# A change to a kernel

A Trainium2 kernel in Tile for eight cores. Each change is traced through the code before it is run; then its result is given, and at the end why.

## The inputs

From the reference program:

~~~python
D_MODEL = 1024
BATCH = 1
SEQ = 1024
DEPTH = 1
GRID_W = 64
CTX_LEN = 256
MIX_WIDTH = D_MODEL
FOURIER_HEAD_DIM = 64
FOURIER_WIDTH = MIX_WIDTH // 4
FOURIER_HEADS = FOURIER_WIDTH // FOURIER_HEAD_DIM
SSD_WIDTH = MIX_WIDTH - FOURIER_WIDTH
SSD_HEAD_DIM = 64
SSD_HEADS = SSD_WIDTH // SSD_HEAD_DIM
SSD_GROUPS = 4
SSD_STATE = 128
GROUP_STATE = SSD_GROUPS * SSD_STATE
CONV_WIDTH = 3
CHUNK = 128
D_FF = 2816
N_MOD = 9
MACARON_WEIGHT = 0.5
EPS = 1e-6
CONV_DIM = GROUP_STATE + SSD_WIDTH + GROUP_STATE
PROJ_WIDTH = FOURIER_WIDTH + SSD_WIDTH + CONV_DIM + 2 * SSD_HEADS
kernel_name = 'hybrid_fourier_ssd_dit_layer'
_drawn_inputs = setup_float32
def setup_float32(seed: int = 0) -> dict:
    key = jax.random.key(0)
    ks = iter(jax.random.split(key, 32))
    f32 = jnp.float32
    L = DEPTH
    def normal(shape, scale=1.0):
        return scale * jax.random.normal(next(ks), shape, f32)
    def gain(shape):
        return 1.0 + 0.1 * jax.random.normal(next(ks), shape, f32)
    d = {}
    d['x'] = normal((BATCH, SEQ, D_MODEL))
    d['c'] = normal((BATCH, D_MODEL))
    d['ctx'] = normal((BATCH, CTX_LEN, D_MODEL))
    d['c_ctx'] = normal((D_MODEL,))
    d['ada_w'] = normal((L, D_MODEL, N_MOD * D_MODEL), D_MODEL ** -0.5)
    d['ada_b'] = normal((L, N_MOD * D_MODEL), 0.02)
    d['ffn1_norm_pre'] = gain((L, D_MODEL))
    d['ffn1_norm_post'] = gain((L, D_MODEL))
    d['ffn1_w_gate'] = normal((L, D_MODEL, D_FF), D_MODEL ** -0.5)
    d['ffn1_w_up'] = normal((L, D_MODEL, D_FF), D_MODEL ** -0.5)
    d['ffn1_w_down'] = normal((L, D_FF, D_MODEL), D_FF ** -0.5)
    d['mix_norm_pre'] = gain((L, D_MODEL))
    d['mix_norm_post'] = gain((L, D_MODEL))
    d['w_in'] = normal((L, D_MODEL, PROJ_WIDTH), D_MODEL ** -0.5)
    d['fourier_w'] = normal((L, FOURIER_HEADS, FOURIER_HEAD_DIM, FOURIER_HEAD_DIM), FOURIER_HEAD_DIM ** -0.5)
    d['conv_w'] = normal((L, CONV_WIDTH, CONV_DIM), CONV_WIDTH ** -0.5)
    d['conv_b'] = normal((L, CONV_DIM), 0.02)
    dt_init = jnp.exp(jax.random.uniform(next(ks), (L, 2, SSD_HEADS), f32, math.log(1e-3), math.log(1e-1)))
    d['dt_bias'] = dt_init + jnp.log(-jnp.expm1(-dt_init))
    d['a_log'] = jnp.log(jax.random.uniform(next(ks), (L, 2, SSD_HEADS), f32, 1.0, 16.0))
    d['d_skip'] = gain((L, SSD_HEADS))
    d['ssd_norm'] = gain((L, SSD_WIDTH))
    d['w_out'] = normal((L, MIX_WIDTH, D_MODEL), MIX_WIDTH ** -0.5)
    d['ffn2_norm_pre'] = gain((L, D_MODEL))
    d['ffn2_norm_post'] = gain((L, D_MODEL))
    d['ffn2_w_gate'] = normal((L, D_MODEL, D_FF), D_MODEL ** -0.5)
    d['ffn2_w_up'] = normal((L, D_MODEL, D_FF), D_MODEL ** -0.5)
    d['ffn2_w_down'] = normal((L, D_FF, D_MODEL), D_FF ** -0.5)
    return d
def setup_float32(seed=0):
    import zlib
    import numpy as np
    out = dict(_drawn_inputs(seed))
    spreads = {}
    factors = {'ctx': 4.456, 'c_ctx': 2.676, 'conv_b': 5.161, 'd_skip': 4.935}
    for name, (base, spread) in spreads.items():
        noise = np.random.default_rng([zlib.crc32(name.encode()), seed]).standard_normal(out[name].shape)
        drawn = base * np.exp(spread * noise) if base else spread * noise
        out[name] = jnp.asarray(drawn.astype(out[name].dtype))
    for name, factor in factors.items():
        out[name] = (out[name] * factor).astype(out[name].dtype)
    return out
def setup_inputs():
    return {k: jnp.asarray(v).astype(jnp.bfloat16) for k, v in setup_float32(0).items()}
~~~

## The kernel

This version passes the check below. Parts that the changes do not touch are left out, as marked.

~~~python
import contextlib
import numpy as np
import ml_dtypes
import concourse.bass as bass
from concourse import mybir
from concourse.libnrt import PhysicalAddress, get_dma_mask_from_physical, logical_to_physical_core_id
BF = mybir.dt.bfloat16
F32 = mybir.dt.float32
ACT = mybir.ActivationFunctionType
ALU = mybir.AluOpType
G8 = [list(range(8))]
ORD = {mybir.EngineType.PE, mybir.EngineType.Activation, mybir.EngineType.DVE, mybir.EngineType.SP}
NX = 130
NCX = 34
NT = NX + NCX
EPS = 1e-6
RING = 20
NEG = -1.0e9
def input_shard_spec():
    r8 = ("core_a", "core_b", "hbm")
    return {"ada_w": (None, r8, None), "c": (None, r8), "c_ctx": (r8,)}
def _to_rank0(arm):
    node = arm.node_id_4 & 1
    base = arm.logical - arm.logical % 8
    ps = arm.pa.phys
    assert logical_to_physical_core_id(arm.logical, node, trn_type="TRN2") == ps
    pd = logical_to_physical_core_id(base, node, trn_type="TRN2")
    mask = get_dma_mask_from_physical(ps, pd)
    return arm.logical % 8, PhysicalAddress.from_phys(pd), mask, bin(mask).count("1")
def _consts():
# ... lines 31 to 46 left out
    for r in range(8):
# ... lines 48 to 67 left out
        after, before = (gt, lt) if fwd else (lt, gt)
# ... lines 69 to 74 left out
        for mm in range(8):
            m[1, :, mm, :, mm] = 0.0
            for jj in range(8):
                src = range(jj) if fwd else range(jj + 1, 8)
                for ii in src:
                    m[0, ii, mm, jj, mm] = 0.0
# ... lines 81 to 85 left out
def kernel(tc, ins, outs):
# ... lines 87 to 100 left out
    ):
        _ms = es.enter_context(tc.manual_schedule(engines=ORD))
        def sb(shape, dt, name, bufs=1, tag=None):
            return ap_.tile(shape, dt, name=name, tag=tag or name, bufs=bufs)
        def ps(shape, name, dt=F32, tag=None, bufs=2):
            return pp.tile(shape, dt, name=name, tag=tag or name, bufs=bufs)
        rows = lambda ap: ap.rearrange("(r p) -> r p", p=128)
        cvec = cp.tile([128, 2], BF, name="cvec")
# ... lines 109 to 113 left out
        wg0, wu0 = (wpool.tile([128, 8, 256], BF, name="wgt", tag="wg", bufs=RING) for _ in range(2))
# ... lines 115 to 117 left out
        pc = cp.tile([128, 2156], BF, name="pc")
        nc.sync.dma_start(out=pc[:, 2048:2156], in_=d_pc[bass.ds(pid, 1), :, 2048:2156].rearrange("o p f -> p (o f)"))
        sh = cp.tile([128, 11 * 128], BF, name="sh")
# ... lines 121 to 127 left out
        v1 = cp.tile([80, 128], BF, name="v1")
        nc.sync.dma_start(out=v1[0:72, :], in_=rows(ins["ada_b"][0]))
        nc.sync.dma_start(out=v1[72:80, :], in_=rows(ins["ffn1_norm_pre"][0]))
        CT = pc[:, 0:2048].rearrange("p (i s l) -> p i s l", i=8, s=2)
        HM = pc[:, 2048:2052]
        SEL = pc[0:64, 2052:2088]
        SMASK = pc[:, 2088:2152]
        CMASK, E0, E1 = pc[:, 2152:2153], pc[0:2, 2153:2154], pc[0:2, 2154:2155]
        v3 = cp.tile([40, 128], BF, name="v3")
        v2 = cp.tile([62, 128], BF, name="v2")
        rowv = cp.tile([128, 1852], BF, name="rowv")
        nc.gpsimd.memset(rowv[:], 0.0)
        scn = cp.tile([16, 192], F32, name="scn")
        fw = cp.tile([128, 2, 128], BF, name="fw")
        nc.gpsimd.memset(fw[:], 0.0)
        def ada_load(t0, nt):
            dst = awx[:, 2048:6144] if t0 == 40 else awb[:, (t0 - 16) * 128:(t0 - 16 + nt) * 128]
            nc.sync.dma_start(out=dst, in_=ins["ada_w"][0][:, t0 * 128:(t0 + nt) * 128])
        late = []
        def small(o, i):
            late.append(lambda: nc.sync.dma_start(out=o, in_=i))
# ... lines 149 to 162 left out
        DEP = mybir.DependencyInfo(mybir.DependencyClass.Sync, mybir.DependencyReason.DATA)
        gate = []
        def stream(out_, in_, depth):
            ins_ = nc.sync.dma_start(out=out_, in_=in_)
            ins_ = getattr(ins_, "ins", ins_)
            if gate:
                tc.add_manual_dep(ins_, gate.pop(), DEP)
            if depth and len(chain) >= depth:
                tc.add_manual_dep(ins_, chain[-depth].name, DEP)
            chain.append(ins_)
        def load_cols(w, c0, width, depth=0):
            t = wpool.tile([128, 8, 256], BF, name="wgt", tag="wg", bufs=RING)
            stream(t[:, :, 0:width], w[:, c0:c0 + width].rearrange("(k p) n -> p k n", p=128), depth)
            return t
        def load_down(w, q, depth=0, blocks=((0, 8), (8, 8), (16, 6))):
            ts = {}
            for f0, n in blocks:
                t = wpool.tile([128, 8, 256], BF, name="wdt", tag="wg", bufs=RING)
                stream(t[:, 0:n, :], w[f0 * 128:(f0 + n) * 128, q * 256:(q + 1) * 256].rearrange("(k p) n -> p k n", p=128), depth)
                ts.update({f0 + k: t[:, k, :] for k in range(n)})
            return ts
        def load_ffn(pre, depth=0, hook=None):
            g, u = [], []
            for i in range(11):
                g.append(load_cols(ins[pre + "_w_gate"][0], i * 256, 256, depth) if i else wg0)
                if hook:
                    hook(2 * i)
                u.append(load_cols(ins[pre + "_w_up"][0], i * 256, 256, depth) if i else wu0)
                if hook:
                    hook(2 * i + 1)
# ... lines 193 to 198 left out
        sc = cp.tile([128, 2], BF, name="sc")
        nc.scalar.activation(sc[:], cvec[:], ACT.Silu)
        mhalf = cp.tile([128, 1], F32, name="mhalf")
        nc.vector.memset(mhalf[:], -0.5)
        onesb = cp.tile([128, 512], BF, name="onesb")
        nc.vector.memset(onesb[:], 1.0)
        ones = onesb[:, 0:128]
        onesm = cp.tile([128, 1], BF, name="onesm")
        nc.vector.memset(onesm[:], 1.0 / 1024.0)
        onesm2 = cp.tile([128, 1], BF, name="onesm2")
        nc.vector.memset(onesm2[:], 2.0 / 1024.0)
        mods = cp.tile([128, 72, 2], F32, name="mods")
        v1t = cp.tile([128, 128], F32, name="v1t")
        v2t = cp.tile([128, 62], F32, name="v2t")
        def ada_part(t0, nt, name, tag, pt=("s", 1)):
            pa = ps([128, 32, 2], "pa", tag=pt[0], bufs=pt[1])
            src = awb if t0 else awx
            t0 = t0 - 16 if t0 else 0
            for t in range(nt):
                nc.tensor.matmul(pa[:, t, :], lhsT=src[:, (t0 + t) * 128:(t0 + t + 1) * 128], rhs=sc[:],
                                 start=True, stop=True, skip_group_check=True)
            mine = cp.tile([128, 2 * nt], F32, name="mine" + name)
            mc = nc.vector.tensor_copy(mine[:], pa[:, 0:nt, :].rearrange("p t v -> p (t v)"))
            allp = sb([128, 8, 2 * nt], F32, "allp" + name, tag=tag)
            with tc.collective(replica_groups=G8, shared_outs=[allp[:]], sems=1) as cc:
                inc = cc.remote_dma_broadcast_einops(allp[:], mine[:], remote_sem=cc.sems[0], repeat="R p f -> S p R f")
                trig = cc.last_trigger
                cc.wait_inc(cc.sems[0], inc, acquire=[allp[:]])
            t0 = t0 + 16 if src is awb else 0
            mv = mods[:, t0:t0 + nt, :]
            def finish(between=None):
                nc.vector.tensor_reduce(out=mv.rearrange("p t v -> p (t v)"), in_=allp[:].rearrange("p r f -> p f r"), axis=mybir.AxisListType.X, op=ALU.add)
                if between:
                    between()
                nc.vector.tensor_tensor(mv, mv, v1t[:, t0:t0 + nt].unsqueeze(2).to_broadcast([128, nt, 2]), op=ALU.add)
            return finish, getattr(mc, "ins", mc)
        def scale_vec(mi, gi, name):
            t = cp.tile([128, 8, 2], F32, name=name)
            nc.vector.scalar_tensor_tensor(t[:], mods[:, mi * 8:mi * 8 + 8, :], 1.0,
                                           v1t[:, gi:gi + 8].unsqueeze(2).to_broadcast([128, 8, 2]),
                                           op0=ALU.add, op1=ALU.mult)
            return t
        def gate_vec(mi, gi, w, name):
            t = cp.tile([128, 8, 2], F32, name=name)
            nc.vector.scalar_tensor_tensor(t[:], mods[:, mi * 8:mi * 8 + 8, :], w,
                                           v1t[:, gi:gi + 8].unsqueeze(2).to_broadcast([128, 8, 2]),
                                           op0=ALU.mult, op1=ALU.mult)
            return t
        fin_a, trig_a = ada_part(0, 16, "a", "gy")
        def hook(i):
            if i == 1:
                gate.append(trig_a.name)
            elif i == 5:
                ada_load(16, 8)
            if i >= 2 and late:
                late.pop(0)()
# ... lines 255 to 260 left out
        nc.vector.scalar_tensor_tensor(junk2[:], xc[:], 1.0, xc[:], op0=ALU.mult, op1=ALU.mult, accum_out=ms0[0:64, 1:2])
        nc.vector.tensor_scalar(ms0[:], ms0[:], 1.0 / 1024.0, EPS, op0=ALU.mult, op1=ALU.add)
        ms0b = sb([128, 2], BF, "ms0b")
        nc.gpsimd.tensor_tensor(ms0b[:], ms0[:], mhalf[:, 0:1].to_broadcast([128, 2]), op=ALU.pow)
        XT = sb([128, 8, NT], BF, "XT", bufs=2, tag="X2")
# ... lines 266 to 285 left out
        def xn_mul(q):
            nc.vector.tensor_tensor(xn0[:, 2 * q:2 * q + 2, :], XT[:, 2 * q:2 * q + 2, :], rb0[:].unsqueeze(1).to_broadcast([128, 2, NT]), op=ALU.mult)
# ... lines 288 to 292 left out
        def ssq_mm(p, sq, k, n):
            m = n // 2
            for b in range(2):
                nc.tensor.matmul(p[0:m, b:b + 1], lhsT=sq[:, k, b * m:b * m + m], rhs=onesm[:],
                                 start=(k == 0 and b == 0), stop=(k == 7), skip_group_check=True)
        def affine_k(h, xn, k, A, bi, groups):
            g = None
            for (c0, c1, v) in groups:
                a, s_ = A[:, k, v:v + 1], mods[:, bi * 8 + k, v:v + 1]
                if v == 1 and k not in (3, 7):
                    g = nc.gpsimd.tensor_scalar(h[:, k, c0:c1], xn[:, k, c0:c1], a, s_, op0=ALU.mult, op1=ALU.add)
                    g = getattr(g, "ins", g)
                elif v == 0 and k % 2 == 0:
                    nc.scalar.activation(h[:, k, c0:c1], xn[:, k, c0:c1], ACT.Identity, scale=a, bias=s_)
                else:
                    nc.vector.tensor_scalar(h[:, k, c0:c1], xn[:, k, c0:c1], a, s_, op0=ALU.mult, op1=ALU.add)
            return g
        def warm(n):
            p = ps([128, 512], "warm", tag="d", bufs=3)
            for _ in range(n):
                nc.tensor.matmul(p[:], lhsT=onesb[:, 0:128], rhs=onesb[:], start=True, stop=True, skip_group_check=True)
        def post_pre(ydts, X, sX, Gt, A, bi, groups, fill):
# ... lines 315 to 319 left out
            def sums(k):
                for j, src in enumerate((sq[:, k, :], prods[:, 0, k, :], prods[:, 1, k, :])):
                    for b in range(2):
                        nc.tensor.matmul(p[0:m, 2 * j + b:2 * j + b + 1], lhsT=src[:, b * m:b * m + m], rhs=(onesm, onesm, onesm2)[j][:],
                                         start=(k == 0 and j == 0 and b == 0), stop=(k == 7), skip_group_check=True)
# ... lines 325 to 334 left out
            sums(7)
            warm(6)
            st6 = sb([82, 6], F32, "st6")
            r12 = sb([82, 4], F32, "r12")
            rb12 = sb([82, 4], BF, "rb12")
            ms = sb([82, 2], F32, "ms", bufs=2)
            nc.vector.tensor_scalar(ms[:], p[0:m, 0:2], EPS, None, op0=ALU.add)
            nc.vector.tensor_copy(st6[:], p[0:m, 0:6])
            nc.gpsimd.tensor_tensor(r12[:, 0:2], ms[:], mhalf[0:m, 0:1].to_broadcast([m, 2]), op=ALU.pow)
            nc.scalar.activation(rb12[:, 0:2], r12[:, 0:2], ACT.Copy)
            t1 = sb([82, 2], F32, "t1")
            for src, dst in ((st6[:, 4:6], t1), (sX, t1)):
                for b in range(2):
                    a_ = st6[:, 2 + b:3 + b] if dst is t1 and src is not sX else t1[:, b:b + 1]
                    nc.vector.scalar_tensor_tensor(t1[:, b:b + 1], a_, r12[:, b:b + 1], src[:, b:b + 1], op0=ALU.mult, op1=ALU.add)
            nc.vector.tensor_scalar(t1[:], t1[:], 0.0, EPS, op0=ALU.max, op1=ALU.add)
            nc.gpsimd.tensor_tensor(rb12[:, 2:4], t1[:], mhalf[0:m, 0:1].to_broadcast([m, 2]), op=ALU.pow)
            rbs = []
# ... lines 353 to 364 left out
            steps = {
                "y": lambda q: nc.vector.tensor_tensor(yg[:, s2[q], :], yg[:, s2[q], :], rbs[0], op=ALU.mult),
                "x": lambda q: nc.vector.tensor_tensor(X2[:, s2[q], :], X[:, s2[q], :], yg[:, s2[q], :], op=ALU.add),
                "n": lambda q: nc.vector.tensor_tensor(xn[:, s2[q], :], X2[:, s2[q], :], rbs[1], op=ALU.mult),
                "h": lambda q: [affine_k(h, xn, k, A, bi, groups) for k in (2 * q, 2 * q + 1)],
# ... lines 370 to 379 left out
        def ffn_up(h, n, gw, uw, between=None, korder=range(8)):
            a = sb([128, 4096], BF, "ffa", tag="A")[:, 0:22 * NT].rearrange("p (f n) -> p f n", f=22)
            for i in range(11):
                pg = ps([128, 2, 256], "pg", tag="g")
                pu = ps([128, 2, 256], "pu", tag="u")
                if i == 0:
                    for j, k in enumerate(korder):
                        for w, p in ((gw[i], pg), (uw[i], pu)):
                            for f in range(2):
                                nc.tensor.matmul(p[:, f, 0:n], lhsT=w[:, k, f * 128:(f + 1) * 128], rhs=h[:, k, 0:n],
                                                 start=(j == 0 and f == 0), stop=(j == 7), skip_group_check=True)
                else:
                    for w, p in ((gw[i], pg), (uw[i], pu)):
                        for f in range(2):
# ... lines 394 to 398 left out
                sg = sb([128, 2, NT], BF, "sg", bufs=2)
                nc.scalar.activation(sg[:, :, 0:n], pg[:, :, 0:n], ACT.Silu)
                nc.vector.tensor_tensor(a[:, 2 * i:2 * i + 2, 0:n], pu[:, :, 0:n], sg[:, :, 0:n], op=ALU.mult)
            return a
        def ffn_down(a, n, dw):
            for q in range(4):
                pys = [ps([128, 512], "py", tag="d", bufs=3) for _ in range(2)]
                for e, f0, f1 in ((0, 0, 16), (1, 0, 16), (0, 16, 22), (1, 16, 22)):
                    for f in range(f0, f1):
                        nc.tensor.matmul(pys[e][:, 0:n], lhsT=dw[q][f][:, e * 128:e * 128 + 128], rhs=a[:, f, 0:n],
                                         start=(f == 0), stop=(f == 21))
                    if f1 == 22:
                        yield pys[e][:, 0:n]
        GR = [(0, NX, 0), (NX, NT, 1)]
        GX = [(0, 128, 0)]
# ... lines 414 to 417 left out
        diag = cp.tile([128, 42, 128], BF, name="diag")
        a24 = cp.tile([128, 48], F32, name="a24")
        dbig = cp.tile([128, 768], BF, name="dbig")
        fm = cp.tile([128, 2, 256], BF, name="fm")
        gb = cp.tile([128, 1024], BF, name="gb")
        sX = cp.tile([82, 2], F32, name="sX")
        E0f = cp.tile([2, 2], F32, name="E0f")
# ... lines 425 to 454 left out
        win = ins["w_in"][0]
        wcol = {}
        def load_win(cols, depth):
            for c0 in cols:
                wcol[c0] = load_cols(win, c0, 24 if c0 == 2816 else 256, depth)
        ada_load(24, 16)
        load_win((2816, 2304), 0)
        nc.sync.dma_start(out=sh[:, 128:1408], in_=d_sh[:, 128:1408])
        g2, u2 = [], []
        def load_gu(i, depth):
            g2.append(load_cols(ins["ffn2_w_gate"][0], i * 256, 256, depth))
            u2.append(load_cols(ins["ffn2_w_up"][0], i * 256, 256, depth))
# ... lines 467 to 471 left out
        minec = cp.tile([128, 64], F32, name="minec")
        def fill0():
            warm(8)
        def fill1():
            pf = ps([128, 2, 256], "pf", tag="d", bufs=3)
            fm_ps.append(pf)
            for pr in range(2):
                nc.tensor.matmul(pf[:, pr, 0:128], lhsT=C2, rhs=fw[:, pr, :], start=True, stop=True, skip_group_check=True)
                nc.tensor.matmul(pf[:, pr, 128:256], lhsT=S2, rhs=fw[:, pr, :], start=True, stop=True, skip_group_check=True)
            warm(3)
        def set_Am():
            nc.vector.scalar_tensor_tensor(Am[:], mods[:, 32:40, :], 1.0, v1t[:, 88:96].unsqueeze(2).to_broadcast([128, 8, 2]),
                                           op0=ALU.add, op1=ALU.mult)
        Am = cp.tile([128, 8, 2], F32, name="Am")
        def fill3():
            f, t = ada_part(24, 16, "d", "gy", ("u", 2))
            later["fin"] = f
            gate.append(t.name)
            load_win((2560,), 0)
            ada_load(40, 32)
            load_win((1536, 1792, 2048), 0)
            load_win((0, 1024, 1280), 2)
        def fill2(X2):
            warm(2)
        XA, h = post_pre(ffn_down(act1, NT, d1), XT, sX, Gt1, Am, 3, GR, (fill0, fill1, fill2, fill3))
        pdt = ps([128, 512], "pdt", tag="s", bufs=1)
# ... lines 498 to 500 left out
        for k in range(8):
            nc.tensor.matmul(pdt[:, 0:24], lhsT=h[:, k, 1:129], rhs=wcol[2816][:, k, 0:24], start=False, stop=(k == 7), skip_group_check=True)
            nc.tensor.matmul(pdt[:, 24:48], lhsT=h[:, k, 35:163], rhs=wcol[2816][:, k, 0:24], start=False, stop=(k == 7), skip_group_check=True)
            for i in range(2):
                for a in range(2):
                    nc.tensor.matmul(pj[i][:, a, 0:NT], lhsT=wcol[2304 + 256 * i][:, k, a * 128:(a + 1) * 128], rhs=h[:, k, 0:NT],
                                     start=(k == 0 and a == 0), stop=(k == 7), skip_group_check=True)
            nc.tensor.transpose(pxa[:, k, :], XA[:, k, 1:129], IDN)
        ut = sb([128, 14, NT], BF, "ut")
        open_pj = []
        def half(a0, a, n, tag="g"):
            if a == 0:
                open_pj.append(ps([128, 2, 256], "pj", tag=tag, bufs=3 if tag == "d" else 2))
            p = open_pj[-1]
            col = 1024 + (a0 + a) * 128
            for k in range(8):
                nc.tensor.matmul(p[:, a, 0:n], lhsT=wcol[col - col % 256][:, k, col % 256:col % 256 + 128], rhs=h[:, k, 0:n],
                                 start=(k == 0), stop=(k == 7), skip_group_check=True)
            if a == 1:
                nc.vector.tensor_copy(ut[:, a0:a0 + 2, 0:n], p[:, :, 0:n])
        def proj(a0, n):
            half(a0, 0, n)
            half(a0, 1, n)
        def mask(t0, t1, ctx):
            for c0, st, m0 in ((0, 129, 0), (130, 33, 2))[0:2 if ctx else 1]:
                nc.vector.tensor_tensor(ut[:, t0:t1, c0:c0 + st + 1:st], ut[:, t0:t1, c0:c0 + st + 1:st],
                                        HM[:, m0:m0 + 2].unsqueeze(1).to_broadcast([128, t1 - t0, 2]), op=ALU.mult)
        def conv_rows(t0, w, win0, m0, brow, dst, tag="u"):
            p = ps([128, 512], "pcv", tag=tag, bufs=3 if tag == "d" else 2)
            nc.tensor.matmul(p[:, 0:w * 128], lhsT=ones, rhs=rowv[:, brow:brow + w * 128],
                             start=True, stop=False, skip_group_check=True)
            for a in range(w):
                for k in range(3):
                    nc.tensor.matmul(p[:, a * 128:(a + 1) * 128], lhsT=ut[:, t0 + a, win0 + k:win0 + k + 128], rhs=diag[:, k * 14 + t0 + a, :],
                                     start=False, stop=(k == 2), skip_group_check=True)
            nc.scalar.activation(dst[m0:128, :], p[m0:128, 0:w * 128], ACT.Silu)
        def conv_cols(t0, brow, dst):
            p = ps([128, 4, 128], "pcv", tag="u")
            for a in range(4):
                nc.tensor.matmul(p[:, a, :], lhsT=rowv[:, brow + a * 128:brow + (a + 1) * 128], rhs=ones,
                                 start=(a == 0), stop=False, skip_group_check=True)
                for k in range(3):
                    nc.tensor.matmul(p[:, a, :], lhsT=diag[:, k * 14 + t0 + a, :], rhs=ut[:, t0 + a, k:k + 128],
                                     start=False, stop=(k == 2), skip_group_check=True)
            nc.scalar.activation(dst[:], p[:], ACT.Silu)
        dtv = sb([128, 48], F32, "dtv")
        tmp = sb([128, 48], F32, "dttmp")
# ... lines 548 to 552 left out
        nc.scalar.activation(tmp[:], tmp[:], ACT.Ln, bias=1.0)
        nc.vector.scalar_tensor_tensor(dtv[:], dtr_[:], 0.0, tmp[:], op0=ALU.max, op1=ALU.add)
        dta = sb([128, 48], BF, "dta")
        nc.vector.tensor_tensor(dta[:], dtv[:], a24[:], op=ALU.mult)
# ... lines 557 to 561 left out
        def decays():
            d3 = dta[:].rearrange("p (b c) -> p b c", b=2)
            o3 = pdc[:, 0:48].rearrange("p (b c) -> p b c", b=2)
            nc.tensor.matmul(pdc[:, 48:96], lhsT=ones, rhs=dta[:], start=True, stop=True, skip_group_check=True)
            nc.tensor.matmul(o3[:, :, 0:12], lhsT=LS, rhs=d3[:, :, 0:12], start=True, stop=True, skip_group_check=True)
            nc.tensor.matmul(o3[:, :, 12:24], lhsT=US, rhs=d3[:, :, 12:24], start=True, stop=True, skip_group_check=True)
            nc.vector.tensor_scalar(lam2[:], pdc[0:2, 48:72], E0f[:, 0:1], None, op0=ALU.mult)
            i = nc.vector.scalar_tensor_tensor(lam2[:], pdc[0:2, 72:96], E0f[:, 1:2], lam2[:], op0=ALU.mult, op1=ALU.add)
            return getattr(i, "ins", i)
        nc.scalar.activation(ut[:, 12:14, :], pj[1][:, :, 0:NT], ACT.Copy)
        half(4, 0, NT, "d")
        half(4, 1, NT)
        pa = ps([128, 32, 2], "pa", tag="u")
        for t in range(32):
# ... lines 576 to 584 left out
        def conv_ctx(t0, n, eng):
            acc = sb([128, 6, 32], F32, "cacc", bufs=2)[:, 0:n, :]
            tmp_ = sb([128, 6, 32], F32, "ctmp", bufs=2)[:, 0:n, :]
            vb = lambda c: v2t[:, c:c + n].unsqueeze(2).to_broadcast([128, n, 32])
            for k in range(3):
                eng.tensor_tensor(tmp_ if k else acc, ut[:, t0:t0 + n, 130 + k:162 + k], vb(14 * k + t0), op=ALU.mult)
                eng.tensor_tensor(acc, acc, tmp_ if k else vb(48 + t0), op=ALU.add)
            return acc
        accb = conv_ctx(10, 4, nc.vector)
# ... lines 594 to 605 left out
        def e_front(u_):
            tri = (U, L)[u_ // 4]
            pe = ps([128, 3, 128], "pe", tag="d", bufs=3)
            for j in range(3):
                nc.tensor.matmul(pe[:, j, :], lhsT=dta[:, u_ * 3 + j:u_ * 3 + j + 1].to_broadcast([128, 128]), rhs=tri,
                                 start=(j == 0), stop=False, skip_group_check=True)
            nc.scalar.activation(Ce[:, u_], pe[:], ACT.Exp)
            return pe
        def e_back(u_, pe):
            ntri, msk = ((NU, MF), (NL, MB))[u_ // 4]
            nc.tensor.matmul(pe[:], lhsT=ntri, rhs=dta[:, u_ * 3:u_ * 3 + 3].unsqueeze(2).to_broadcast([128, 3, 128]),
                             start=False, stop=False, skip_group_check=True)
            nc.tensor.matmul(pe[:], lhsT=IDN, rhs=msk.unsqueeze(1).to_broadcast([128, 3, 128]), start=False, stop=True, skip_group_check=True)
            nc.scalar.activation(Mt[:, u_], pe[:], ACT.Exp)
# ... lines 620 to 625 left out
        def ufhalf(a):
            for k in range(8):
                nc.tensor.matmul(puf[:, a, :], lhsT=wcol[0][:, k, a * 128:(a + 1) * 128], rhs=h[:, k, 1:129],
                                 start=(k == 0), stop=(k == 7), skip_group_check=True)
        prev = None
        for i, u_ in enumerate(order):
# ... lines 632 to 635 left out
            if 1 <= i <= 4:
                half((6, 8)[(i - 1) // 2], (i - 1) % 2, NT)
            elif i >= 5 and i < 7:
                ufhalf(i - 5)
# ... lines 640 to 654 left out
            if i == 6:
                uf = sb([128, 2, 128], BF, "uf")
                psw = ps([128, 3, 64], "psw", tag="s", bufs=1)
                for j in range(3):
                    nc.tensor.matmul(psw[:, j, :], lhsT=la[:, j, :], rhs=scn[:, 128:192], start=True, stop=True, skip_group_check=True)
                nc.vector.tensor_tensor(wm[:], psw[:], SMASK.unsqueeze(1).to_broadcast([128, 3, 64]), op=ALU.add)
                nc.vector.tensor_copy(uf[:], puf[:])
        e_back(*prev)
        nc.scalar.preload_act_table(ACT.Silu)
        xs = sb([128, 768], BF, "xs")
        br = sb([128, 512], BF, "br")
# ... lines 666 to 674 left out
        def scaled(dst, src, m0, vec, b, eng):
            hv = lambda t: t[m0:128, b * 384:(b + 1) * 384].rearrange("p (h e) -> p h e", e=64)
            eng.tensor_tensor(hv(dst), hv(src), vec[m0:128, 6 * b:6 * b + 6].unsqueeze(2).to_broadcast([128 - m0, 6, 64]), op=ALU.mult)
        st_last = [None]
        def state_mm(kind, b, engs):
            bsrc, xsrc = ((brc, xdc), (br, xd))[kind]
            for d in range(2):
# ... lines 682 to 687 left out
                if engs[d] is nc.scalar:
                    nc.scalar.activation(st[kind][:, q:q + 2, :], p[:], ACT.Copy)
                else:
                    st_i = nc.vector.tensor_copy(st[kind][:, q:q + 2, :], p[:])
                    st_last[0] = getattr(st_i, "ins", st_i)
        def row_diag(vec):
            gdg = sb([128, 8, 128], BF, "gdg", tag="sq")
            nc.gpsimd.tensor_tensor(gdg[:], IDN.unsqueeze(1).to_broadcast([128, 8, 128]), vec[:, :, 0:1].to_broadcast([128, 8, 128]), op=ALU.mult)
            return gdg
        def row_of(gdg):
            for hf in range(2):
                pgb = ps([128, 512], "pgb", tag="d", bufs=3)
                nc.tensor.matmul(pgb[:], lhsT=ones, rhs=gdg[:, 4 * hf:4 * hf + 4, :], start=True, stop=True, skip_group_check=True)
                nc.scalar.activation(gb[:, hf * 512:(hf + 1) * 512], pgb[:], ACT.Copy)
        pqa = sb([128, 8, 512], BF, "pqa", tag="A")
# ... lines 703 to 705 left out
        def state_send(kind):
            base = 64 if kind == 0 else 0
            rinc.append(cc.remote_dma_broadcast_einops(rcv[base:base + 64, :, :], st[kind][:], remote_sem=cc.sems[0], rearrange="R (n m) S f -> S (R m) n f", sizes={"m": 8}))
            return getattr(cc.last_trigger, "ins", cc.last_trigger)
        def ctx_rows(c, i0, n):
            p = ps([128, 512], "pcx", tag="u")
            for i in range(n):
                nc.tensor.matmul(p[:, i * 128:(i + 1) * 128], lhsT=c[:, 32 * (i0 + i):32 * (i0 + i) + 128], rhs=IDN, start=True, stop=True, skip_group_check=True)
            return p
        def ctx_scaled(b):
            p = ctx_rows(cact[1], 3 * b, 3)
            for d in range(2):
                v = dec[96:128, 24 + 12 * d + 6 * b:30 + 12 * d + 6 * b].unsqueeze(2).to_broadcast([32, 6, 64])
                nc.vector.tensor_tensor(xdc[d][96:128, b * 384:(b + 1) * 384].rearrange("p (h e) -> p h e", e=64),
                                        p[96:128, 0:384].rearrange("p (h e) -> p h e", e=64), v, op=ALU.mult)
# ... lines 721 to 726 left out
        nc.vector.tensor_copy(xar[:], pxa[:].rearrange("p k r -> p (k r)"))
        nc.scalar.activation(cact[0][:, 96:], accb.rearrange("p t r -> p (t r)"), ACT.Silu)
        conv_rows(10, 4, 0, 0, 1280, br)
        mvc = mods[:, 40:72, :]
        nc.vector.tensor_reduce(out=mvc.rearrange("p t v -> p (t v)"), in_=allc[:].rearrange("p r f -> p f r"), axis=mybir.AxisListType.X, op=ALU.add)
        nc.vector.tensor_tensor(mvc, mvc, v1t[:, 40:72].unsqueeze(2).to_broadcast([128, 32, 2]), op=ALU.add)
        Gtm = gate_vec(5, 96, 1.0, "Gtm")
        A2, Gt2 = scale_vec(7, 104, "A2"), gate_vec(8, 112, 0.5, "Gt2")
        gdg = row_diag(Gtm)
        conv_rows(4, 3, 0, 0, 512, xs[:, 0:384], "d")
        conv_rows(7, 3, 0, 0, 896, xs[:, 384:768], "d")
        proj(0, NX)
        nc.scalar.activation(cact[1][:, 96:], accx.rearrange("p t r -> p (t r)"), ACT.Silu)
        for d in range(2):
            scaled(xd[d], xs, 0, dec[:, 12 * d:12 * d + 12], 0, (nc.vector, nc.gpsimd)[d])
        bt = sb([128, 4, 128], BF, "bt")
        pbt = ps([128, 4, 128], "pbt", dt=BF, tag="u")
        for g in range(4):
            nc.tensor.transpose(pbt[:, g, :], br[:, g * 128:(g + 1) * 128], IDN)
        nc.scalar.activation(bt[:], pbt[:], ACT.Copy)
        p = ctx_rows(cact[0], 0, 4)
        nc.scalar.activation(brc[96:128, :], p[96:128, :], ACT.Copy)
        ctx_scaled(0)
        state_mm(1, 0, (nc.scalar, nc.scalar))
        for d in range(2):
            scaled(xd[d], xs, 0, dec[:, 12 * d:12 * d + 12], 1, (nc.vector, nc.gpsimd)[d])
        ctx_scaled(1)
        proj(2, NX)
        mask(0, 4, False)
        state_mm(0, 0, (nc.scalar, nc.scalar))
        state_mm(1, 1, (nc.scalar, nc.vector))
        trig_x = state_send(1)
        state_mm(0, 1, (nc.scalar, nc.vector))
        trig_c = state_send(0)
        gate.append(st_last[0].name)
        load_gu(0, 0)
        cc.wait_inc(cc.sems[0], sum(rinc), acquire=[rcv[:]])
        cc.wait_inc(cc.sems[1], qinc, acquire=[pqa[:]])
        cm.__exit__(None, None, None)
        for d in range(2):
            for b in range(2):
                scaled(xw[d], xs, 0, dtv[:, 12 * d:12 * d + 12], b, nc.gpsimd)
        xk = sb([128, 768], BF, "xk")
        nc.gpsimd.tensor_tensor(xk[:], xs[:], dbig[:], op=ALU.mult)
        ct = sb([128, 4, 128], BF, "ct")
        conv_cols(0, 0, ct)
        zs = sb([128, 768], BF, "zs")
        def z_half(half):
            pz = ps([128, 512], "pz", tag="u")
            c = half * 512
            for j in range(2 if half == 0 else 1):
                for k in range(8):
                    nc.tensor.matmul(pz[:, j * 256:(j + 1) * 256], lhsT=h[:, k, 1:129], rhs=wcol[256 + c + j * 256][:, k, :],
                                     start=(k == 0), stop=(k == 7), skip_group_check=True)
            wd = 512 if half == 0 else 256
            nc.scalar.activation(zs[:, c:c + wd], pz[:, 0:wd], ACT.Silu)
        pcb = ps([128, 4, 128], "pcb", tag="g")
        for g in range(4):
            nc.tensor.matmul(pcb[:, g, :], lhsT=bt[:, g, :], rhs=ct[:, g, :], start=True, stop=True, skip_group_check=True)
        cb = sb([128, 4, 128], BF, "cb")
        nc.vector.tensor_copy(cb[:], pcb[:])
        def kernel_mul(T, v, us):
            for u_ in us:
                g = u_ % 4
                nc.vector.tensor_tensor(T[:, u_], T[:, u_], v[:, g:g + 1, :].to_broadcast([128, 3, 128]), op=ALU.mult)
        kernel_mul(Mt, cb, order)
        kernel_mul(Ce, ct, order[0:3])
        z_half(0)
        z_half(1)
        hs = sb([128, 8, 3, 64], BF, "hs", tag="st0")
        hprev = sb([128, 8, 192], BF, "hprev", tag="st1")
        for j in range(3):
            p = ps([128, 512], "ph", tag="g")
            for z in range(2):
                nc.tensor.matmul(p[64 * z:64 * z + 64, :], lhsT=wsc[:, j, :], rhs=rcv[:, 8 * z:8 * z + 8, j * 64:(j + 1) * 64],
                                 start=True, stop=True, skip_group_check=True)
            if j == 1:
                nc.vector.tensor_copy(hs[:, :, j, :], p[:].rearrange("p (n e) -> p n e", e=64))
            else:
                hs_i = nc.scalar.activation(hs[:, :, j, :], p[:].rearrange("p (n e) -> p n e", e=64), ACT.Copy)
        kernel_mul(Ce, ct, order[3:])
        with tc.collective(replica_groups=G8, shared_outs=[hprev[:]], sems=1) as cc:
            inc = 0
            for z in range(2):
                inc += cc.remote_dma_broadcast_einops(hprev[64 * z:64 * z + 64, :, :], hs[64 * z:64 * z + 64].rearrange("p n h e -> p (n h e)"),
                                                      remote_sem=cc.sems[0], rearrange="R (S m) (n f) -> S (n m) R f", sizes={"m": 8, "n": 8})
            trig_h = getattr(cc.last_trigger, "ins", cc.last_trigger)
            cc.wait_inc(cc.sems[0], inc, acquire=[hprev[:]])
        jk = sb([128, 512], BF, "jk")
        sxx = sb([128, 2], F32, "sxx")
        for hf in range(2):
            sxx_i = nc.scalar.activation(jk[:], xar[:, hf * 512:(hf + 1) * 512], ACT.Square, scale=1.0 / 32.0, accum_out=sxx[:, hf:hf + 1])
            if hf == 0:
                gate.append(getattr(sxx_i, "ins", sxx_i).name)
        for i in range(1, 11):
            load_gu(i, 0)
        d2 = [load_down(ins["ffn2_w_down"][0], q) for q in range(4)]
        py2 = [ps([128, 512], "pyy", tag="u") for _ in range(2)]
        gy = sb([128, 768], BF, "gy")
        gsq = sb([128, 768], BF, "gsq")
        gss = [sb([128, 2], F32, "gss%d" % b) for b in range(2)]
        yb = sb([128, 768], BF, "yb")
        cat = sb([128, 8, 128], BF, "cat", tag="cat")
        for b in range(2):
            nc.tensor.matmul(py2[b][:, 0:384], lhsT=IDN, rhs=xk[:, b * 384:(b + 1) * 384], start=True, stop=False, skip_group_check=True)
            for hh in range(6):
                hd = b * 6 + hh
                for d in range(2):
                    nc.tensor.matmul(py2[b][:, hh * 64:hh * 64 + 64], lhsT=Mt[:, d * 4 + hd // 3, hd % 3, :], rhs=xw[d][:, hd * 64:hd * 64 + 64],
                                     start=False, stop=False, skip_group_check=True)
        row_of(gdg)
        pfo = ps([128, 2, 128], "pfo", tag="g")
        def fourier(a):
            for i in range(8):
                for s in range(2):
                    nc.tensor.matmul(pfo[:, a, :], lhsT=pqa[:, i, a * 256 + s * 128:a * 256 + (s + 1) * 128], rhs=CT[:, i, s, :],
                                     start=(i == 0 and s == 0), stop=(i == 7 and s == 1), skip_group_check=True)
        fourier(0)
        fourier(1)
        for b in range(2):
            for hh in range(6):
                hd = b * 6 + hh
                for d in range(2):
                    u_ = d * 4 + hd // 3
                    nc.tensor.matmul(py2[b][:, hh * 64:hh * 64 + 64], lhsT=Ce[:, u_, hd % 3, :], rhs=hprev[:, u_, (hd % 3) * 64:(hd % 3) * 64 + 64],
                                     start=False, stop=(d == 1), skip_group_check=True)
        po0 = ps([128, 512], "po", tag="g")
        po1 = [ps([128, 512], "po", tag="u") for _ in range(2)]
        po = [po0[:, 0:256], po0[:, 256:512], po1[0][:, 0:256], po1[1][:, 0:256]]
        def outproj(ks, cs):
            for k in ks:
                for c in cs:
                    nc.tensor.matmul(po[c], lhsT=cat[:, k, :], rhs=wo[c][:, k, :],
                                     start=(k == 0 and c != 1), stop=(k == 7), skip_group_check=True)
        def sq_act(b, g):
            c = slice(g * 192, g * 192 + 192)
            nc.scalar.activation(gsq[:, c], gy[:, c], ACT.Square, accum_out=gss[b][:, g % 2:g % 2 + 1])
        def sq_dve(b, g):
            c = slice(g * 192, g * 192 + 192)
            nc.vector.scalar_tensor_tensor(gsq[:, c], gy[:, c], 1.0, gy[:, c], op0=ALU.mult, op1=ALU.mult, accum_out=gss[b][:, g % 2:g % 2 + 1])
        def gate_mul(b):
            sl = slice(b * 384, b * 384 + 384)
            nc.vector.tensor_tensor(gy[:, sl], py2[b][:, 0:384], zs[:, sl], op=ALU.mult)
        def gstd(b):
            nc.vector.tensor_scalar(gss[b][:], gss[b][:], 1.0 / 192.0, EPS, op0=ALU.mult, op1=ALU.add)
            nc.gpsimd.tensor_tensor(gss[b][:], gss[b][:], mhalf[:, 0:1].to_broadcast([128, 2]), op=ALU.pow)
        def gscale(b):
            for g in (2 * b, 2 * b + 1):
                nc.vector.tensor_scalar(yb[:, g * 192:(g + 1) * 192], gy[:, g * 192:(g + 1) * 192], gss[b][:, g % 2:g % 2 + 1], None, op0=ALU.mult)
        def ytrans(b):
            pyt = ps([128, 3, 128], "pyt", dt=BF, tag="d", bufs=3)
            for t in range(3):
                nc.tensor.transpose(pyt[:, t, :], yb[:, (3 * b + t) * 128:(3 * b + t + 1) * 128], IDN)
            for t in range(3):
                w = v2t[:, 42 + 3 * b + t:43 + 3 * b + t]
                if t == b:
                    nc.vector.tensor_scalar(cat[:, 2 + 3 * b + t, :], pyt[:, t, :], w, None, op0=ALU.mult)
                else:
                    nc.scalar.activation(cat[:, 2 + 3 * b + t, :], pyt[:, t, :], ACT.Copy, scale=w)
        gate_mul(0)
        nc.scalar.activation(cat[:, 0:2, :], pfo[:], ACT.Copy)
        sq_act(0, 0)
        sq_dve(0, 1)
        gate_mul(1)
        gstd(0)
        sq_act(1, 2)
        sq_dve(1, 3)
        gstd(1)
        gscale(0)
        gscale(1)
        outproj(range(0, 2), (0, 1))
        outproj(range(0, 2), (2, 3))
        warm(4)
        ytrans(0)
        warm(2)
        ytrans(1)
        outproj(range(2, 5), (0, 1))
        outproj(range(5, 8), (0, 1))
        outproj(range(2, 8), (2,))
        outproj(range(2, 8), (3,))
        def row_part(parts, i, ms):
            if i == 0:
                nc.vector.tensor_scalar(ms[:], parts[:, 0:1], 1.0 / 1024.0, EPS, op0=ALU.mult, op1=ALU.add)
            else:
                nc.vector.scalar_tensor_tensor(ms[:], parts[:, i:i + 1], 1.0 / 1024.0, ms[:], op0=ALU.mult, op1=ALU.add)
        def row_rstd(ms):
            r = sb([128, 1], F32, "rr", bufs=2)
            i = nc.gpsimd.tensor_tensor(r[:], ms[:], mhalf[:, 0:1], op=ALU.pow)
            later["pow"] = getattr(i, "ins", i)
            return r
        ms1, ms3 = (sb([128, 1], F32, "rms%d" % i) for i in range(2))
        ms2 = [sb([128, 1], F32, "rmt%d" % i) for i in range(3)]
        yrow = sb([128, 1024], BF, "yrow", tag="prc")
        xrow = sb([128, 1024], BF, "xrow")
        q1, qxy, qyy = (sb([128, 3], F32, n) for n in ("q1", "qxy", "qyy"))
        hs2 = [slice(0, 512), slice(512, 1024)]
        pcs = [slice(0, 512), slice(512, 768), slice(768, 1024)]
        pos = [po0[:], po[2], po[3]]
        jd = sb([128, 768], BF, "jd", tag="gsq")
        jk2 = sb([128, 1024], BF, "jk2", tag="orow")
        jsq = [jk[:], jk2[:, 512:768], jk2[:, 768:1024]]
        jyy = [jk2[:, 0:512], jk[:, 0:256], jk[:, 256:512]]
        jxy = [jd[:, 0:512], jd[:, 512:768], jd[:, 0:256]]
        def sq_po(i):
            nc.scalar.activation(jsq[i], pos[i], ACT.Square, accum_out=q1[:, i:i + 1])
        def yg_mul(i):
            nc.vector.tensor_tensor(yrow[:, pcs[i]], pos[i], gb[:, pcs[i]], op=ALU.mult)
        def sums_yx(i):
            nc.scalar.activation(jyy[i], yrow[:, pcs[i]], ACT.Square, scale=1.0 / 32.0, accum_out=qyy[:, i:i + 1])
            nc.vector.scalar_tensor_tensor(jxy[i], xar[:, pcs[i]], 2.0 / 1024.0, yrow[:, pcs[i]], op0=ALU.mult, op1=ALU.mult, accum_out=qxy[:, i:i + 1])
        nc.vector.tensor_scalar(ms2[0][:], sxx[:, 0:1], sxx[:, 1:2], EPS, op0=ALU.add, op1=ALU.add)
        sq_po(0)
        yg_mul(0)
        row_part(q1, 0, ms1)
        sums_yx(0)
        sq_po(1)
        yg_mul(1)
        row_part(q1, 1, ms1)
        sums_yx(1)
        sq_po(2)
        nc.vector.tensor_tensor(ms2[1][:], qxy[:, 0:1], qxy[:, 1:2], op=ALU.add)
        nc.vector.tensor_tensor(ms2[2][:], qyy[:, 0:1], qyy[:, 1:2], op=ALU.add)
        row_part(q1, 2, ms1)
        r1 = row_rstd(ms1)
        yg_mul(2)
        sums_yx(2)
        warm(10)
        nc.vector.tensor_tensor(ms2[1][:], ms2[1][:], qxy[:, 2:3], op=ALU.add)
        nc.vector.tensor_tensor(ms2[2][:], ms2[2][:], qyy[:, 2:3], op=ALU.add)
        nc.vector.scalar_tensor_tensor(ms2[1][:], ms2[2][:], r1[:, 0:1], ms2[1][:], op0=ALU.mult, op1=ALU.add)
        nc.vector.scalar_tensor_tensor(ms2[0][:], ms2[1][:], r1[:, 0:1], ms2[0][:], op0=ALU.mult, op1=ALU.add)
        nc.vector.tensor_scalar(ms2[0][:], ms2[0][:], EPS, None, op0=ALU.max)
        r2 = row_rstd(ms2[0])
        dg = [sb([128, 128], BF, "dg%d" % i) for i in range(2)]
        nc.vector.tensor_scalar(dg[0][:], IDN, r2[:, 0:1], None, op0=ALU.mult)
        nc.vector.tensor_scalar(dg[1][:], IDN, r2[:, 0:1], r1[:, 0:1], op0=ALU.mult, op1=ALU.mult)
        h = sb([128, 8, NT], BF, "h", bufs=1)
        pts = [ps([128, 4, 128], "pxt", tag="d", bufs=3) for _ in range(2)]
        for kb in range(2):
            for i, src in enumerate((xar, yrow)):
              for k in range(4 * kb, 4 * kb + 4):
                nc.tensor.matmul(pts[k // 4][:, k % 4, :], lhsT=src[:, k * 128:(k + 1) * 128], rhs=dg[i][:],
                                 start=(i == 0 and k % 4 == 0), stop=(i == 1), skip_group_check=True)
        for k in range(8):
            a, s_ = A2[:, k, 0:1], mods[:, 48 + k, 0:1]
            if k < 4:
                nc.scalar.activation(h[:, k, 0:128], pts[0][:, k, :], ACT.Identity, scale=a, bias=s_)
            else:
                nc.vector.tensor_scalar(h[:, k, 0:128], pts[1][:, k - 4, :], a, s_, op0=ALU.mult, op1=ALU.add)
        for hf in range(2):
            nc.vector.scalar_tensor_tensor(xrow[:, hs2[hf]], yrow[:, hs2[hf]], r1[:, 0:1], xar[:, hs2[hf]], op0=ALU.mult, op1=ALU.add)
        def between2(i):
            if i == 4:
                with tc.issue_after(later["pow"]):
                    gdg2 = row_diag(Gt2)
                row_of(gdg2)
        act2 = ffn_up(h, 128, g2, u2, between2, (0, 4, 1, 5, 2, 6, 3, 7))
        orow = sb([128, 1024], BF, "orow")
        ogb = [wpool.tile([128, 8, 256], BF, name="og", tag="wg", bufs=RING) for _ in range(4)]
        for o in ogb:
            nc.gpsimd.memset(o[:], 0.0)
        qs = sb([128, 4], F32, "qs")
        jk = sb([128, 256], BF, "jk", tag="gsq")
        for q in range(4):
            py = ps([128, 512], "py", tag="d", bufs=3)
            for f in range(22):
                nc.tensor.matmul(py[:, 0:256], lhsT=act2[:, f, 0:128], rhs=d2[q][f], start=(f == 0), stop=(f == 21))
            nc.scalar.activation(jk[:], py[:, 0:256], ACT.Square, accum_out=qs[:, q:q + 1])
            if q < 3:
                nc.vector.tensor_tensor(yrow[:, q * 256:(q + 1) * 256], py[:, 0:256], gb[:, q * 256:(q + 1) * 256], op=ALU.mult)
            row_part(qs, q, ms3)
        nc.vector.tensor_tensor(yrow[:, 768:1024], py[:, 0:256], gb[:, 768:1024], op=ALU.mult)
        rr = row_rstd(ms3)
        with tc.collective(replica_groups=G8, shared_outs=[o[:] for o in ogb], sems=4) as cc:
            for q in range(4):
                cs = slice(q * 256, (q + 1) * 256)
                nc.vector.scalar_tensor_tensor(orow[:, cs], yrow[:, cs], rr[:, 0:1], xrow[:, cs], op0=ALU.mult, op1=ALU.add)
            for arm in tc.SwitchCoreId([mybir.EngineType.Pool], n=512):
                r, pa0, mask, n = _to_rank0(arm)
# ... lines 1006 to 1014 left out
~~~

## The check

Each version is built for the chip and then run in the instruction-level simulator with its race detector on. The run must end, and the outputs must be finite and agree with the reference within bounds. A version can fail by a data race, a semaphore race, a deadlock, NaN or inf, wrong values, a read of memory that it has not written, or a refusal by the build. The simulator fills memory that was never written with NaN and refuses most reads of bytes that still belong to an earlier tile. Tile gives a tile its slot at its first write; tiles of one tag take their slots in the order in which the code first writes them, while other ready work may be reordered; a deadlock over slots is found when the kernel is built.

## Change 1, to the kernel above

~~~diff
--- before.py
+++ after.py
@@ -771,15 +771,14 @@
         ct = sb([128, 4, 128], BF, "ct")
         conv_cols(0, 0, ct)
         zs = sb([128, 768], BF, "zs")
-        def z_half(half):
-            pz = ps([128, 512], "pz", tag="u")
-            c = half * 512
-            for j in range(2 if half == 0 else 1):
-                for k in range(8):
-                    nc.tensor.matmul(pz[:, j * 256:(j + 1) * 256], lhsT=h[:, k, 1:129], rhs=wcol[256 + c + j * 256][:, k, :],
-                                     start=(k == 0), stop=(k == 7), skip_group_check=True)
-            wd = 512 if half == 0 else 256
-            nc.scalar.activation(zs[:, c:c + wd], pz[:, 0:wd], ACT.Silu)
+        pz = [ps([128, 512], "pz", tag="u") for _ in range(2)]
+        def z_quarter(c):
+            for k in range(8):
+                nc.tensor.matmul(pz[c // 2][:, (c % 2) * 256:(c % 2) * 256 + 256], lhsT=h[:, k, 1:129], rhs=wcol[256 + c * 256][:, k, :],
+                                 start=(k == 0), stop=(k == 7), skip_group_check=True)
+        def z_silu(b, wd):
+            nc.scalar.activation(zs[:, b * 512:b * 512 + wd], pz[b][:, 0:wd], ACT.Silu)
+        z_quarter(0)
         pcb = ps([128, 4, 128], "pcb", tag="g")
         for g in range(4):
             nc.tensor.matmul(pcb[:, g, :], lhsT=bt[:, g, :], rhs=ct[:, g, :], start=True, stop=True, skip_group_check=True)
@@ -791,12 +790,13 @@
                 nc.vector.tensor_tensor(T[:, u_], T[:, u_], v[:, g:g + 1, :].to_broadcast([128, 3, 128]), op=ALU.mult)
         kernel_mul(Mt, cb, order)
         kernel_mul(Ce, ct, order[0:3])
-        z_half(0)
-        z_half(1)
+        z_quarter(1)
+        z_silu(0, 512)
+        z_quarter(2)
         hs = sb([128, 8, 3, 64], BF, "hs", tag="st0")
         hprev = sb([128, 8, 192], BF, "hprev", tag="st1")
         for j in range(3):
-            p = ps([128, 512], "ph", tag="g")
+            p = ps([128, 512], "ph", tag="gdg"[j], bufs=(2, 3, 2)[j])
             for z in range(2):
                 nc.tensor.matmul(p[64 * z:64 * z + 64, :], lhsT=wsc[:, j, :], rhs=rcv[:, 8 * z:8 * z + 8, j * 64:(j + 1) * 64],
                                  start=True, stop=True, skip_group_check=True)
@@ -804,6 +804,7 @@
                 nc.vector.tensor_copy(hs[:, :, j, :], p[:].rearrange("p (n e) -> p n e", e=64))
             else:
                 hs_i = nc.scalar.activation(hs[:, :, j, :], p[:].rearrange("p (n e) -> p n e", e=64), ACT.Copy)
+        z_silu(1, 256)
         kernel_mul(Ce, ct, order[3:])
         with tc.collective(replica_groups=G8, shared_outs=[hprev[:]], sems=1) as cc:
             inc = 0
@@ -896,9 +897,9 @@
         gscale(1)
         outproj(range(0, 2), (0, 1))
         outproj(range(0, 2), (2, 3))
-        warm(4)
+        warm(2)
         ytrans(0)
-        warm(2)
+        warm(1)
         ytrans(1)
         outproj(range(2, 5), (0, 1))
         outproj(range(5, 8), (0, 1))
@@ -931,26 +932,29 @@
             nc.scalar.activation(jsq[i], pos[i], ACT.Square, accum_out=q1[:, i:i + 1])
         def yg_mul(i):
             nc.vector.tensor_tensor(yrow[:, pcs[i]], pos[i], gb[:, pcs[i]], op=ALU.mult)
-        def sums_yx(i):
+        nc.vector.tensor_scalar(ms2[0][:], sxx[:, 0:1], sxx[:, 1:2], EPS, op0=ALU.add, op1=ALU.add)
+        def sum_yy(i):
             nc.scalar.activation(jyy[i], yrow[:, pcs[i]], ACT.Square, scale=1.0 / 32.0, accum_out=qyy[:, i:i + 1])
+        def sum_xy(i):
             nc.vector.scalar_tensor_tensor(jxy[i], xar[:, pcs[i]], 2.0 / 1024.0, yrow[:, pcs[i]], op0=ALU.mult, op1=ALU.mult, accum_out=qxy[:, i:i + 1])
-        nc.vector.tensor_scalar(ms2[0][:], sxx[:, 0:1], sxx[:, 1:2], EPS, op0=ALU.add, op1=ALU.add)
-        sq_po(0)
+        for i in range(3):
+            sq_po(i)
         yg_mul(0)
+        sum_yy(0)
         row_part(q1, 0, ms1)
-        sums_yx(0)
-        sq_po(1)
+        sum_xy(0)
+        row_part(q1, 1, ms1)
         yg_mul(1)
-        row_part(q1, 1, ms1)
-        sums_yx(1)
-        sq_po(2)
+        sum_yy(1)
+        row_part(q1, 2, ms1)
+        yg_mul(2)
+        sum_yy(2)
+        r1 = row_rstd(ms1)
+        sum_xy(1)
+        sum_xy(2)
+        warm(13)
         nc.vector.tensor_tensor(ms2[1][:], qxy[:, 0:1], qxy[:, 1:2], op=ALU.add)
         nc.vector.tensor_tensor(ms2[2][:], qyy[:, 0:1], qyy[:, 1:2], op=ALU.add)
-        row_part(q1, 2, ms1)
-        r1 = row_rstd(ms1)
-        yg_mul(2)
-        sums_yx(2)
-        warm(10)
         nc.vector.tensor_tensor(ms2[1][:], ms2[1][:], qxy[:, 2:3], op=ALU.add)
         nc.vector.tensor_tensor(ms2[2][:], ms2[2][:], qyy[:, 2:3], op=ALU.add)
         nc.vector.scalar_tensor_tensor(ms2[1][:], ms2[2][:], r1[:, 0:1], ms2[1][:], op0=ALU.mult, op1=ALU.add)
~~~

### Trace

1. The diff, hunk by hunk.
 a. `z_half` becomes `pz` (two tiles, PSUM tag "u"), `z_quarter(c)` and `z_silu(b, wd)`. `z_quarter(0)` is placed before `pcb`.
 b. After the `kernel_mul` calls: `z_quarter(1)`, `z_silu(0, 512)`, `z_quarter(2)`. The `ph` tiles take tags "g", "d", "g" with bufs 2, 3, 2.
 c. `z_silu(1, 256)` goes after the three `hs` copies.
 d. `warm(4)`/`warm(2)` become `warm(2)`/`warm(1)` on tag "d".
 e. `sums_yx` splits into `sum_yy` (ScalarE) and `sum_xy` (VectorE). The three `sq_po` come first, `row_part`, `yg_mul` and `row_rstd` are reordered, and `warm(10)` becomes `warm(13)`. Buffers: `q1`, `qxy`, `qyy`, `ms1`, `ms2`, `jk`, `jk2`, `jd`, `yrow`.

2. Indices of hunk a. Old half 0 had c=0: j=0 used `wcol[256]` into columns 0:256, and j=1 used `wcol[512]` into 256:512. Old half 1 had c=512 and used `wcol[768]` into 0:256. New c=0: `pz[0]`, columns 0:256, `wcol[256]`. c=1: `pz[0]`, 256:512, `wcol[512]`. c=2: `pz[1]`, 0:256, `wcol[768]`. `z_silu(0, 512)` fills `zs` 0:512 and `z_silu(1, 256)` fills 512:768. All 768 columns are written under the name that `gate_mul` reads. Same mapping.

3. Does the `start` of `z_quarter(1)` spoil quarter 0, now that other matmuls stand between? The Trainium skill states that a first matmul clears has_written bits over the whole 2 KiB bank but leaves the data. Quarter 0 has had all eight k by then and takes no later accumulating matmul, so its sums stay. The intervening `pcb` matmuls go to a tag "g" tile, which is another bank. Quarter 1 at k=0 overwrites its own columns and k=1..7 add there. Sums intact.

4. Slots of tag "u" (2). The order of first writes is `pcv` of `conv_cols(0, 0, ct)`, `pz[0]`, `pz[1]`, `py2[0]`, `py2[1]`. Between the two `pz` writes only "g" and "d" tiles are first written, so allocating both early changes nothing: the order is the old one. `pz[0]` needs the tile before `pcv` released, whose readers stand earlier in code. `pz[1]` needs `pcv` released by the `ct` Silu, ahead of `z_silu(0, 512)` on ScalarE. `py2[0]` needs `z_silu(0, 512)` and `py2[1]` needs `z_silu(1, 256)`; both are ahead in the code.

5. Can the delayed `z_silu(1, 256)` close a cycle? ScalarE order: silu 0, `hs` copy 0, `hs` copy 2, silu 1, then the `sxx` squares. Copies 0 and 2 need `ph` 0 and `ph` 2. TensorE issues those after `z_quarter(2)` and before any `py2` matmul, and they need `rcv`, whose sends and wait come earlier. Nothing on the path to `ph` needs silu 1. The gate on `sxx_i` holds back later weight loads only, and TensorE needs none of those for `ph`. No cycle there.

6. Is `wcol[256]` available at the earlier place, or does its load depend on something behind `pcb`? The `load_win` line for 256, 512 and 768 is left out. From `load_gu(0, 0)` through the z code every line is printed, and none loads those columns; so the loads precede in code. SP is kept in order, and the gate put there, `st_last`, is popped by `load_gu(0, 0)` itself. Moving the read up past `pcb`, which writes no ring slot, gives those loads no new dependence on `pcb`.

7. Slots for `ph`. Tag "g" (2): `proj(2, NX)`'s tile, `pcb`, `ph0`, `ph2`, `pfo`, `po0`. `ph0` needs the `proj(2, NX)` tile released by its VectorE copy. `ph2` needs `pcb` released by `nc.vector.tensor_copy(cb[:], pcb[:])`, before the `kernel_mul` calls. `pfo` needs `ph0` and `po0` needs `ph2`, both read by the `hs` copies. Tag "d" (3): `ph1` follows earlier "d" tiles such as the two `conv_rows` ones, whose Silu readers are ahead. `state_mm`'s tile is partly left out, but its shown copies also stand earlier. Afterwards come the two `pgb`; the VectorE copy for j=1 releases `ph1`. The bank count stays at g 2, u 2, d 3, s 1, that is 8.

8. Order on VectorE around `ph1`: `cb`, `kernel_mul(Mt)`, `kernel_mul(Ce, ct, order[0:3])`, the `hs` j=1 copy, `kernel_mul(Ce, ct, order[3:])`. TensorE needs none of the multiplies to write `ph1`. All three `hs` writes still precede the collective that reads `hs`. Clean.

9. Hunk d and `warm(13)`: `warm` makes one "d" tile whatever n is, and no one reads it. The tile count is as before: a warm, `pyt`, a warm, `pyt`, a warm, then two `pts`. Only matmul counts changed.

10. Hunk e on ScalarE: sq0, sq1, sq2, yy0, yy1, yy2. Scratch: sq0 writes `jk` 0:512, sq1 `jk2` 512:768, sq2 `jk2` 768:1024, yy0 `jk2` 0:512, yy1 `jk` 0:256, yy2 `jk` 256:512. The overlaps are sq0 with yy1 and yy2, all on ScalarE and in the one tile `jk`, so Tile's write-after-write dependencies order them; the contents are never read. `jk2` is now first written by sq1, still ahead of `orow` in the "orow" slot.

11. Hunk e on VectorE, in order: `ms2[0]`, yg0, part 0, xy0, part 1, yg1, part 2, yg2, xy1, xy2, then the adds. Part i reads `q1[:, i:i + 1]`, written by sq i earlier in code. Part 0 initialises `ms1` and 1 and 2 add. `row_rstd(ms1)` comes after part 2 and nothing writes `ms1` later, so `r1` is the full mean. xy1 and xy2 read `yrow` pieces 1 and 2 after yg1 and yg2. `jd` 0:256 is rewritten by xy2 after xy0 on the same engine.

12. Are the sums complete when added? `ms2[1] = qxy0 + qxy1` comes after xy1; `ms2[2] = qyy0 + qyy1` after yy0 and yy1; the third columns are added next, after xy2 and yy2. The `EPS` seed of `ms2[0]` is still written once, ahead of its use.

13. Bank sharing between sq i and yg i: both read `pos[i]`. In code sq i precedes yg i, so Tile orders the same-bank pair one way; ScalarE never needs yg before its sq, because all three sq lead. yy0 needs yg0, which needs sq0; yg1 needs sq1; yg2 needs sq2. The waits run forward only. sq2 needs the last `outproj(range(2, 8), (3,))`, which waits on neither engine's later work.

14. Operand legality and names: `z_silu` is PSUM to SBUF on ScalarE, the split sums keep their old operands, and no Pool instruction gains a PSUM operand. No printed line still calls `z_half` or `sums_yx`.

15. Weighing: values, slots and waits all close. The riskiest new access is `ph1` in a "d" slot, closed by the earlier readers of that tag and by `nc.vector.tensor_copy(hs[:, :, j, :], ...)`. Second is the late `z_silu(1, 256)`, closed by its place before the `py2` matmuls. The left-out load of `wcol[256]` leaves a little doubt. The forecast is a pass.

Verdict before the run: it passes the check (chance of passing: 90 in 100).

### Result

The version passed the check.

## Why change 1 passed

A near version read memory that it had not written, or went out of bounds:

~~~text
concourse.bass_interp.WorkerFailure: Worker process crashed during simulation: 1 (exit code 1), 2 (exit code 1), 3 (exit code 1), 4 (exit code 1), 6 (exit code 1), 7 (exit code 1), 8 (exit code 1)
Worker 1 raised RuntimeError: Attempt to read data for sbuf tensor yrow_2098 (id: 219) accessed memory that's potentially conflicting with
- allc_1339 (line 104, id: 129)
(The other workers' errors are in this exception's `raised`, and on stderr.)
~~~

From that version to this one:

~~~diff
--- before.py
+++ after.py
@@ -940,13 +940,14 @@
         for i in range(3):
             sq_po(i)
-        for i in range(3):
-            sum_yy(i)
         yg_mul(0)
+        sum_yy(0)
         row_part(q1, 0, ms1)
         sum_xy(0)
         row_part(q1, 1, ms1)
         yg_mul(1)
+        sum_yy(1)
         row_part(q1, 2, ms1)
         yg_mul(2)
+        sum_yy(2)
         r1 = row_rstd(ms1)
         sum_xy(1)
~~~

The place most easily broken is the regrouped row sums, where `sum_yy(i)` on ScalarE reads `yrow[:, pcs[i]]` that `yg_mul(i)` on VectorE writes. The tile is `yrow = sb([128, 1024], BF, "yrow", tag="prc")`, so its slot may hold another tile's bytes until the first write.

Tile takes dependencies in the order in which the code traces the instructions, and gives the slot at the first write. A read traced ahead of the write therefore has no producer to wait for. In this version `yg_mul(0)`, `yg_mul(1)` and `yg_mul(2)` each stand before the `sum_yy` and `sum_xy` of the same index, so every read waits for its piece.

The near version ran `for i in range(3): sum_yy(i)` straight after the `sq_po` loop, ahead of every `yg_mul`. Its message says that a read of `yrow_2098` met memory "potentially conflicting with" `allc_1339`: bytes that still counted as an earlier tile's. The message names the two tiles and not the instruction; the reader is likely `sum_yy(0)`, the first printed read of `yrow`. The lines that differ are the position of the three `sum_yy` calls, which this version puts after their multiplies.

On a chip. No chip run of this version is shown, and a pass in the simulator leaves that open.

The trace in hindsight. The forecast was right. Step 13 decided it with "yy0 needs yg0, which needs sq0"; step 11 did the same check for `sum_xy`, and step 12 checked that the sums are complete when added. The ranking in step 15 missed the mark: it named `ph1` and the late `z_silu(1, 256)` as riskiest, while the near version failed at `yrow`, which the trace closed only in passing. Step 6 rested on the left-out `load_win` line; the pass settles that doubt for the simulator. Two phrases are false, and neither changes the forecast: step 11 calls `r1` the full mean, but `row_rstd` raises `ms1`, which holds the mean with `EPS`, to the power -0.5; and step 4 speaks of "g" and "d" tiles first written between the two `pz` writes, where the only PSUM tile is `pcb` of tag "g", since `ph1` comes after `z_quarter(2)`.

To carry over. When a helper is split and its halves are regrouped in loops, check for each index that the write of the piece still stands in the code before its first read, above all for a tile that takes over a shared tag.
